# A change to a kernel

A Trainium2 kernel in Tile for eight cores. Each change is traced through the code before it is run; then its result is given, and at the end why.

## The inputs

From the reference program:

~~~python
D_MODEL = 1024
BATCH = 1
SEQ = 512
DEPTH = 1
HEAD_DIM = 64
MIX_WIDTH = D_MODEL
GROUP_WIDTH = MIX_WIDTH // 4
CONV_WIDTH = 3
POOL_WINDOWS = (2, 4, 8, 16)
POOL_GROUP = GROUP_WIDTH // len(POOL_WINDOWS)
DSA_HEADS = GROUP_WIDTH // HEAD_DIM
IDX_HEADS = 8
IDX_DIM = 64
DSA_TOPK_MAX = 256
MOBA_HEADS = GROUP_WIDTH // HEAD_DIM
MOBA_BLOCK = 256
MOBA_TOPB_MAX = 3
REL_BUCKETS = 32
REL_MAX_DIST = 128
N_ATTN_HEADS = DSA_HEADS + MOBA_HEADS
D_FF = -(-8 * D_MODEL // (3 * 256)) * 256
PLE_DIM = 256
Q_BLOCK = 128
MOBA_Q_BLOCK = 64
RMS_EPS = 1e-6
SPLIT_SIZES = (GROUP_WIDTH, GROUP_WIDTH, GROUP_WIDTH,
               GROUP_WIDTH,
               GROUP_WIDTH, GROUP_WIDTH, GROUP_WIDTH, IDX_HEADS * IDX_DIM, IDX_DIM, IDX_HEADS,
               GROUP_WIDTH, GROUP_WIDTH, GROUP_WIDTH)
IN_COLS = sum(SPLIT_SIZES)
kernel_name = "hybrid_conv_pool_dsa_moba_trunk"
_drawn_inputs = setup_float32
def setup_float32(seed: int = 0) -> dict:
    key = jax.random.key(0)
    ks = jax.random.split(key, 20)
    f32 = jnp.float32
    def nrm(k, shape, scale):
        return jax.random.normal(k, shape, f32) * scale
    def gain(k, shape):
        return 1.0 + 0.05 * jax.random.normal(k, shape, f32)
    return {
        "x": nrm(ks[0], (BATCH, SEQ, D_MODEL), 1.0),
        "p": nrm(ks[1], (DEPTH, BATCH, SEQ, PLE_DIM), 1.0),
        "rel_bias": nrm(ks[2], (N_ATTN_HEADS, REL_BUCKETS), 0.5),
        "g_mix_pre": gain(ks[3], (DEPTH, D_MODEL)),
        "w_in": nrm(ks[4], (DEPTH, D_MODEL, IN_COLS), D_MODEL ** -0.5),
        "conv_w": nrm(ks[5], (DEPTH, CONV_WIDTH, GROUP_WIDTH), CONV_WIDTH ** -0.5),
        "pool_w": nrm(ks[6], (DEPTH, len(POOL_WINDOWS), POOL_GROUP, POOL_GROUP), POOL_GROUP ** -0.5),
        "pool_scale": gain(ks[7], (DEPTH, GROUP_WIDTH)),
        "w_out": nrm(ks[8], (DEPTH, MIX_WIDTH, D_MODEL), MIX_WIDTH ** -0.5),
        "g_mix_post": gain(ks[9], (DEPTH, D_MODEL)),
        "g_ffn_pre": gain(ks[10], (DEPTH, D_MODEL)),
        "w_gate_up": nrm(ks[11], (DEPTH, D_MODEL, 2 * D_FF), D_MODEL ** -0.5),
        "w_down": nrm(ks[12], (DEPTH, D_FF, D_MODEL), D_FF ** -0.5),
        "g_ffn_post": gain(ks[13], (DEPTH, D_MODEL)),
        "g_ple": gain(ks[14], (DEPTH, D_MODEL)),
        "w_ple_gate": nrm(ks[15], (DEPTH, D_MODEL, D_MODEL), D_MODEL ** -0.5),
        "w_ple_proj": nrm(ks[16], (DEPTH, PLE_DIM, D_MODEL), PLE_DIM ** -0.5),
    }
def setup_float32(seed=0):
    import zlib
    import numpy as np
    out = dict(_drawn_inputs(seed))
    spreads = {}
    factors = {'g_ple': 23.858}
    for name, (base, spread) in spreads.items():
        noise = np.random.default_rng([zlib.crc32(name.encode()), seed]).standard_normal(out[name].shape)
        drawn = base * np.exp(spread * noise) if base else spread * noise
        out[name] = __import__('jax').numpy.asarray(drawn.astype(out[name].dtype))
    for name, factor in factors.items():
        out[name] = (out[name] * factor).astype(out[name].dtype)
    return out
def setup_inputs():
    return {k: jnp.asarray(v).astype(jnp.bfloat16) for k, v in setup_float32(0).items()}
~~~

## The kernel

This version passes the check below.

~~~python
import math
import ml_dtypes
import numpy as np
import concourse.bass as bass
from concourse import mybir
from concourse.replica_groups import get_cc_xor_peer_info
F32 = mybir.dt.float32
BF = mybir.dt.bfloat16
I32 = mybir.dt.int32
ALU = mybir.AluOpType
AF = mybir.ActivationFunctionType
AX = mybir.AxisListType.X
GRP = [list(range(8))]
NEG = -1.0e30
EPS = 1e-6
def input_shard_spec():
    return {}
def _bucket(n):
    n = np.maximum(n, 0)
    nf = np.maximum(n, 1).astype(np.float32)
    large = 16 + (np.log(nf / np.float32(16)) / np.float32(math.log(8.0)) * np.float32(16)).astype(np.int32)
    return np.where(n < 16, n, np.minimum(large, 31))
def _consts():
    bf = ml_dtypes.bfloat16
    c = {}
    i = np.arange(1024)
    d = 511 - i
    oh = np.zeros((33, 1024), np.float32)
    oh[_bucket(d), i] = 1.0
    oh[:, d < 0] = 0.0
    oh[32, d < 0] = NEG
    c["oh"] = oh.astype(bf)
    e64 = np.eye(64, dtype=np.float32)
    z = np.zeros((64, 64), np.float32)
    j64 = e64[::-1]
    j2 = np.block([[j64, z], [z, j64]])
    e0 = np.block([[e64, e64], [z, z]])
    e1 = np.block([[z, z], [e64, e64]])
    st = np.concatenate([e64, e64], 0)
    c["mats"] = np.concatenate([j2, e0, e1, st], 1).astype(bf)
    cm = np.zeros((8, 128, 256), np.float32)
    for h in range(2):
        s = 2 * np.arange(256) + h
        for k in range(8):
            t = 64 * k + np.arange(64)
            cm[k, 64 * h:64 * h + 64] = np.where(s[None] <= t[:, None], 1e-30, NEG)
    c["cm"] = cm.reshape(1024, 256).astype(bf)
    ic = np.zeros((8, 128, 2, 64), np.float32)
    for k in range(8):
        t = 64 * k + np.arange(64)
        for g, w in enumerate((2, 4, 8, 16)):
            ic[k, (g % 2) * 64:(g % 2) * 64 + 64, g // 2] = 1.0 / np.minimum(t + 1, w)
    c["ic"] = ic.reshape(1024, 128)
    return c
def kernel(tc, ins, outs):
    nc = tc.nc
    with (
        tc.sbuf_pool(name="sb", bufs=1) as P,
        tc.sbuf_pool(name="wk", bufs=2) as W,
        tc.psum_pool(name="ps", bufs=1) as PS,
        tc.tile_pool(name="dr", bufs=1, space=bass.MemoryType.DRAM) as DR,
        tc.manual_schedule(),
    ):
        _body(tc, nc, ins, outs[0], P, W, PS, DR)
def _body(tc, nc, ins, out, P, W, PS, DR):
    consts = {k: nc.inline_tensor(v, name="k_" + k) for k, v in _consts().items()}
    V, S, G, T = nc.vector, nc.scalar, nc.gpsimd, nc.tensor
    x, w_in = ins["x"][0], ins["w_in"][0]
    def bank(i, name, dt=F32):
        return PS.tile([128, 512 if dt == F32 else 1024], dt, name=name, tag=f"b{i}")
    def sb(name, shape, dt=BF, tag=None):
        return P.tile(shape, dt, name=name, tag=tag or name)
    def after(dma, inst):
        tc.add_manual_dep(dma.ins, inst.ins.name,
                          mybir.DependencyInfo(mybir.DependencyClass.Sync, mybir.DependencyReason.DATA),
                          reason="hold the load back")
    gpr = sb("gpr", [8, 128])
    S.dma_start(out=gpr[:], in_=ins["g_mix_pre"][0].rearrange("(k p) -> k p", p=128))
    relb = sb("relb", [8, 32])
    S.dma_start(out=relb[:], in_=ins["rel_bias"][:, :])
    oh = sb("oh", [33, 1024])
    S.dma_start(out=oh[:], in_=consts["oh"][:, :])
    S.preload_act_table_set("natural_log_exp_and_others")
    wkd = w_in.rearrange("(k p) f -> p k f", p=128)
    xa = sb("xa", [128, 4, 1024], tag="big0")
    for j in range(4):
        nc.sync.dma_start(out=xa[:, j, :], in_=x[128 * j:128 * j + 128, :])
    wik = sb("wik", [128, 8, 72])
    nc.sync.dma_start(out=wik[:], in_=wkd[:, :, 2304:2376])
    wiq = sb("wiq", [128, 8, 512], tag="big1")
    for q in range(4):
        nc.sync.dma_start(out=wiq[:, 2 * q:2 * q + 2], in_=wkd[:, 2 * q:2 * q + 2, 1792:2304])
    pid = nc.sync.partition_id()
    cm = sb("cm", [128, 256])
    nc.sync.dma_start(out=cm[:], in_=consts["cm"][bass.ds(pid * 128, 128), :])
    ones = sb("ones", [128, 128])
    G.memset(ones[:], 1.0)
    idt = sb("idt", [128, 128])
    G.affine_select(out=idt[:], in_=ones[:], pattern=[[-1, 128]], compare_op=ALU.is_equal, fill=0.0, base=0,
                    channel_multiplier=1)
    ident = idt[:]
    onesf = sb("onesf", [128, 128], F32)
    G.memset(onesf[:], 32.0)
    nhalf = sb("nhalf", [128, 1], F32)
    G.memset(nhalf[:], -0.5)
    qs = sb("qs", [128, 1], F32)
    G.memset(qs[:], 1.0)
    G.memset(qs[0:64], 0.125)
    zwin = sb("zwin", [128, 8, 80])
    G.memset(zwin[:, 0, 0:16], 0.0)
    eps = sb("eps", [128, 1], F32)
    G.memset(eps[:], EPS)
    ext = sb("ext", [128, 129], F32)
    G.memset(ext[:, 0:1], 3.0e38)
    bext = sb("bext", [128, 129], F32)
    G.memset(bext[:, 0:1], 3.0e38)
    relT = sb("relT", [33, 8])
    G.memset(relT[32:33, :], 1.0)
    blk = sb("blk", [128, 128])
    G.memset(blk[:], 0.0)
    for h in range(2):
        G.memset(blk[64 * h:64 * h + 64, 64 * h:64 * h + 64], 1.0)
    code = sb("code", [128, 256], I32)
    for h in range(2):
        G.iota(code[64 * h:64 * h + 64, :], pattern=[[-2, 256]], base=511 - h, channel_multiplier=0)
    gpid = G.partition_id()
    def warm(i, n):
        w = bank(i, "warm")
        for _ in range(n):
            T.matmul(w[:, 0:128], lhsT=ones[:], rhs=ones[:], start=True, stop=True)
    tpid = T.partition_id()
    own = bass.ds(tpid * 64, 64)
    warm(7, 18)
    pg = bank(4, "pg", BF)
    T.transpose(pg[:, 0:8], gpr[:], ident[0:8, 0:8])
    gp = sb("gp", [128, 8], F32)
    V.tensor_copy(out=gp[:], in_=pg[:, 0:8])
    prl = bank(6, "prl", BF)
    T.transpose(prl[0:32, 0:8], relb[:], ident[0:8, 0:8])
    S.copy(out=relT[0:32, :], in_=prl[0:32, 0:8])
    ss = sb("ss", [128, 4], F32)
    rs = sb("rs", [128, 4], F32)
    rsx = sb("rsx", [128, 4], F32)
    junk = sb("junk", [128, 1024])
    junk2 = sb("junk2", [128, 1024])
    xg = sb("xg", [128, 8, 512])
    pik = bank(5, "pik")
    PXB = ((0, 0, 0, 0, 1, 1, 2, 2), (3, 3, 3, 3, 4, 4, 7, 7))
    PXO = (0, 1, 2, 3, 0, 1, 0, 1)
    px = {}
    def sumsq(j, eng):
        if eng is V:
            V.scalar_tensor_tensor(out=junk2[:], in0=xa[:, j, :], scalar=1.0, in1=xa[:, j, :], op0=ALU.mult,
                                   op1=ALU.mult, accum_out=ss[:, j:j + 1])
        else:
            S.activation(out=junk[:], in_=xa[:, j, :], func=AF.Square, accum_out=ss[:, j:j + 1])
        G.tensor_scalar(out=ss[:, j:j + 1], in0=ss[:, j:j + 1], scalar1=1024 * EPS, scalar2=None, op0=ALU.add)
        G.tensor_tensor(out=rs[:, j:j + 1], in0=ss[:, j:j + 1], in1=nhalf[:], op=ALU.pow)
        G.tensor_scalar(out=rsx[:, j:j + 1], in0=rs[:, j:j + 1], scalar1=32.0, scalar2=None, op0=ALU.mult)
    def pxs(h, k):
        b = PXB[h][k]
        if b not in px:
            px[b] = bank(b, f"pxt{b}", BF)
        return px[b], 256 * PXO[k]
    def turn(j):
        for k in range(8):
            t, o = pxs(j // 2, k)
            o += 128 * (j % 2)
            T.transpose(t[:, o:o + 128], xa[:, j, 128 * k:128 * k + 128], ident)
    def evac(h):
        for k in range(8):
            t, o = pxs(h, k)
            src, o = t[:, o:o + 256], xg[:, k, 256 * h:256 * h + 256]
            if k < 6:
                V.tensor_scalar(out=o, in0=src, scalar1=gp[:, k:k + 1], scalar2=None, op0=ALU.mult)
            else:
                S.activation(out=o, in_=src, func=AF.Identity, scale=gp[:, k:k + 1])
    def ikmm(h):
        sl = slice(256 * h, 256 * h + 256)
        for k in range(8):
            T.matmul(pik[0:72, sl], lhsT=wik[:, k, 0:72], rhs=xg[:, k, sl], start=k == 0, stop=k == 7,
                     skip_group_check=True)
    def rbc(j):
        dg = sb(f"dg{j}", [128, 128], F32)
        V.tensor_scalar(out=dg[:], in0=ident, scalar1=rs[:, j:j + 1], scalar2=None, op0=ALU.mult)
        T.matmul(prs[:, 128 * j:128 * j + 128], lhsT=onesf[:], rhs=dg[:], start=True, stop=True)
    turn(0)
    sumsq(0, V)
    turn(1)
    sumsq(1, S)
    sumsq(2, S)
    pb = bank(6, "pb")
    for h in range(2):
        T.matmul(pb[64 * h:64 * h + 8, :], lhsT=relT[:], rhs=oh[:, 512 * h:512 * h + 512], start=True, stop=True)
    evac(0)
    turn(2)
    turn(3)
    ikmm(0)
    sumsq(3, S)
    evac(1)
    piq = [bank(2, "piqa"), bank(1, "piqb")]
    for k in range(8):
        T.matmul(pik[0:72, 256:512], lhsT=wik[:, k, 0:72], rhs=xg[:, k, 256:512], start=k == 0, stop=k == 7,
                 skip_group_check=True)
    bvs = sb("bvs", [8, 1024])
    for h in range(2):
        S.copy(out=bvs[:, 512 * h:512 * h + 512], in_=pb[64 * h:64 * h + 8, :])
    ikf = sb("ikf", [72, 512], F32)
    S.copy(out=ikf[:], in_=pik[0:72, :])
    iwT = sb("iwT", [8, 64])
    G.tensor_copy(out=iwT[:], in_=ikf[64:72, bass.ds(gpid * 64, 64)])
    prs = bank(0, "prs")
    for j in range(4):
        rbc(j)
    for k in range(8):
        for m in range(4):
            T.matmul(piq[m // 2][:, 64 * (m % 2):64 * (m % 2) + 64], lhsT=wiq[:, k, 128 * m:128 * m + 128],
                     rhs=xg[:, k, own], start=k == 0 and m % 2 == 0, stop=k == 7, skip_group_check=True)
    pwt = bank(3, "pwt", BF)
    T.transpose(pwt[0:64, 0:8], iwT[:], ident[0:8, 0:8])
    iw = sb("iw", [128, 8], F32)
    S.copy(out=iw[0:64], in_=pwt[0:64, 0:8])
    S.copy(out=iw[64:128], in_=pwt[0:64, 0:8])
    D = sb("D", [128, 4, 64])
    for h in range(2):
        sl = slice(64 * h, 64 * h + 64)
        G.tensor_tensor(out=D[sl], in0=idt[sl, sl].unsqueeze(1).to_broadcast([64, 4, 64]),
                        in1=iw[sl, h::2].unsqueeze(2).to_broadcast([64, 4, 64]), op=ALU.mult)
    warm(7, 4)
    ik = sb("ik", [64, 512])
    V.tensor_tensor(out=ik[:].rearrange("p (h i) -> p i h", h=2), in0=ikf[0:64].rearrange("p (i h) -> p i h", h=2),
                    in1=prs[0:64].rearrange("p (i h) -> p i h", h=2), op=ALU.mult)
    iq = [sb(f"iq{h}", [64, 4, 64]) for h in range(2)]
    for h in range(2):
        sl = slice(64 * h, 64 * h + 64)
        S.copy(out=iq[h][:, 0:2].rearrange("p m f -> p (m f)"), in_=piq[0][sl, 0:128])
        V.tensor_copy(out=iq[h][:, 2:4].rearrange("p m f -> p (m f)"), in_=piq[1][sl, 0:128])
    rB = sb("rB", [128, 512], F32)
    S.copy(out=rB[:], in_=prs[:])
    bvd = DR.tile([8, 1024], BF, name="bvd")
    hoff = pid * 64 + (pid >= 4) * 1096
    wqkv = sb("wqkv", [128, 8, 3, 64])
    for j in range(3):
        nc.sync.dma_start(out=wqkv[:, :, j, :], in_=wkd[:, :, bass.ds(hoff + 1024 + 256 * j, 64)])
    wz = sb("wz", [128, 8, 128])
    nc.sync.dma_start(out=wz[:], in_=wkd[:, :, bass.ds(pid * 128, 128)])
    mats = sb("mats", [128, 448])
    nc.sync.dma_start(out=mats[:], in_=consts["mats"][:, :])
    J2, E0, E1, st2 = mats[:, 0:128], mats[:, 128:256], mats[:, 256:384], mats[:, 384:448]
    xo = sb("xo", [64, 1024])
    nc.sync.dma_start(out=xo[:], in_=x[bass.ds(pid * 64, 64), :])
    ic = sb("ic", [128, 2, 64], F32)
    nc.sync.dma_start(out=ic[:].rearrange("p a b -> p (a b)"), in_=consts["ic"][bass.ds(pid * 128, 128), :])
    pown = sb("pown", [64, 256])
    nc.sync.dma_start(out=pown[:], in_=ins["p"][0, 0, bass.ds(pid * 64, 64), :])
    wo = sb("wo", [128, 8, 1024])
    wod = ins["w_out"][0].rearrange("(k p) f -> p k f", p=128)
    vecs = sb("vecs", [40, 128])
    for n, g in enumerate(("g_mix_post", "g_ffn_pre", "g_ffn_post", "g_ple")):
        nc.sync.dma_start(out=vecs[8 * n:8 * n + 8], in_=ins[g][0].rearrange("(k p) -> k p", p=128))
    nc.sync.dma_start(out=vecs[32:34], in_=ins["pool_scale"][0].rearrange("(k p) -> k p", p=128))
    nc.sync.dma_start(out=vecs[34:40], in_=ins["conv_w"][0].rearrange("w (k p) -> (w k) p", p=128))
    pw = sb("pw", [128, 2, 64])
    for h in range(2):
        nc.sync.dma_start(out=pw[64 * h:64 * h + 64], in_=ins["pool_w"][0].rearrange("(j g) c d -> g c j d", g=2)[h])
    nc.sync.dma_start(out=bvd[:], in_=bvs[:])
    wpp = sb("wpp", [128, 2, 1024])
    nc.sync.dma_start(out=wpp[:], in_=ins["w_ple_proj"][0].rearrange("(k p) f -> p k f", p=128))
    hb = sb("hb", [128, 4, 512])
    bap = bvd[:]
    for h in range(2):
        nc.sync.dma_start(out=hb[64 * h:64 * h + 64],
                          in_=bass.AP(bap.tensor, bap.offset + h * 1024 + 448 - pid * 64,
                                      [[1, 64], [2048, 4], [1, 512]]))
    psc = bank(3, "psc")
    T.matmul(psc[:, 0:256], lhsT=ident, rhs=cm[:], start=True, stop=False, skip_group_check=True)
    rls = []
    for m in range(4):
        rl = sb(f"rl{m}", [128, 512])
        for n, (i, a, b) in enumerate((((4, 0, 512),), ((7, 0, 512),), ((6, 0, 512),), ((1, 0, 256), (2, 256, 512)))[m]):
            pl = bank(i, "pl")
            for h in range(2):
                T.matmul(pl[64 * h:64 * h + 64, 0:b - a], lhsT=iq[h][:, m, :], rhs=ik[:, a:b], start=True, stop=True)
            if (m + n) % 2:
                V.tensor_scalar(out=rl[:, a:b], in0=pl[:, 0:b - a], scalar1=0.0, scalar2=None, op0=ALU.max)
            else:
                S.activation(out=rl[:, a:b], in_=pl[:, 0:b - a], func=AF.Relu)
        rls.append(rl)
    pqk = bank(5, "pqk")
    def qkmm(ks):
        for k in ks:
            T.matmul(pqk[:], lhsT=wqkv[:, k, 0:2, :], rhs=xg[:, k, :], start=k == 0, stop=k == 7)
    qkmm(range(0, 1))
    for m in range(4):
        for h in range(2):
            T.matmul(psc[64 * h:64 * h + 64, 0:256], lhsT=D[:, m, :], rhs=rls[m][:, 256 * h:256 * h + 256],
                     start=False, stop=m == 3, skip_group_check=True)
    sc = sb("sc", [128, 256], F32)
    V.scalar_tensor_tensor(out=sc[:].bitcast(I32), in0=psc[:, 0:256].bitcast(I32), scalar=-512, in1=code[:],
                           op0=ALU.bitwise_and, op1=ALU.bitwise_or)
    wrk = sb("wrk", [128, 256], F32)
    bq = sb("bq", [128, 1], F32)
    def topk(rounds, replace=True):
        for r in rounds:
            cur = sc if r == 0 else wrk
            V.max(out=ext[:, 1 + 8 * r:9 + 8 * r], in_=cur[:])
            if replace:
                V.match_replace(out=wrk[:], in_to_replace=ext[:, 1 + 8 * r:9 + 8 * r], in_values=cur[:],
                                imm_value=-3.0e38)
    kall = sb("kall", [64, 8, 512])
    qall = sb("qall", [64, 8, 64])
    vall = sb("vall", [128, 8, 4, 64])
    zr = sb("zr", [128, 8, 80])
    with tc.collective(replica_groups=GRP, shared_outs=[qall[:], kall[:], vall[:], zr[:]], sems=4) as cc:
        qkmm(range(1, 8))
        topk(range(0, 2))
        qk = sb("qk", [128, 512])
        V.scalar_tensor_tensor(out=qk[:], in0=pqk[:], scalar=qs[:], in1=rB[:], op0=ALU.mult, op1=ALU.mult)
        cc.remote_dma_broadcast_einops(kall[:], qk[64:128, :], remote_sem=cc.sems[0], repeat="R p f -> S p R f")
        cc.remote_dma_broadcast_einops(qall[:], qk[0:64, :].rearrange("p (s f) -> p s f", s=8),
                                       remote_sem=cc.sems[1], rearrange="R p S f -> S p R f")
        pv = bank(3, "pv")
        for j in range(4):
            for k in range(8):
                T.matmul(pv[:, 64 * j:64 * j + 64], lhsT=xg[:, k, 128 * j:128 * j + 128], rhs=wqkv[:, k, 2, :],
                         start=k == 0, stop=k == 7)
        vv = sb("vv", [128, 4, 64])
        for j in range(4):
            vev = S.activation(out=vv[:, j], in_=pv[:, 64 * j:64 * j + 64], func=AF.Identity, scale=rsx[:, j:j + 1])
        cc.remote_dma_broadcast_einops(vall[:], vv[:], remote_sem=cc.sems[2], repeat="R p j f -> S p R j f")
        def logits(a, p, last):
            T.matmul(a[:], lhsT=J2, rhs=hb[:, p, :], start=True, stop=False, skip_group_check=True)
            for h in range(2):
                T.matmul(a[64 * h:64 * h + 64, :], lhsT=qall[:, 2 * p + h, :], rhs=kall[:, 2 * p + h, :],
                         start=False, stop=last, skip_group_check=True)
            return a
        ppo = bank(3, "ppo", BF)
        for k in range(2):
            T.transpose(ppo[:, 64 * k:64 * k + 64], pown[:, 128 * k:128 * k + 128], ident[0:64, 0:64])
        poT = sb("poT", [128, 2, 64])
        S.copy(out=poT[:].rearrange("p k f -> p (k f)"), in_=ppo[:, 0:128])
        pvc = bank(0, "pvc", BF)
        T.transpose(pvc[:, 0:40], vecs[:], ident[0:40, 0:40])
        gv = sb("gv", [128, 40], F32)
        S.copy(out=gv[:], in_=pvc[:, 0:40])
        pxo2 = bank(7, "pxo2", BF)
        for k in range(8):
            T.transpose(pxo2[:, 64 * k:64 * k + 64], xo[:, 128 * k:128 * k + 128], ident[0:64, 0:64])
        xoT = sb("xoT", [128, 8, 64])
        S.copy(out=xoT[:], in_=pxo2[:, 0:512].rearrange("p (k f) -> p k f", k=8))
        cc.wait_inc(cc.sems[0], 16, acquire=[kall[:]])
        cc.wait_inc(cc.sems[1], 16, acquire=[qall[:]])
        a2 = logits(bank(4, "att"), 2, True)
        a3 = logits(bank(1, "att"), 3, True)
        pz = bank(2, "pz")
        for k in range(8):
            T.matmul(pz[:], lhsT=wz[:, k, :], rhs=xg[:, k, :], start=k == 0, stop=k == 7)
        zf = sb("zf", [128, 512], F32)
        S.copy(out=zf[:], in_=pz[:])
        G.tensor_tensor(out=zwin[:, :, 16:80], in0=zf[:].rearrange("p (s f) -> p s f", s=8),
                        in1=rB[:].rearrange("p (s f) -> p s f", s=8), op=ALU.mult)
        zev = G.tensor_copy(out=zwin[:, 1:8, 0:16], in_=zwin[:, 0:7, 64:80])
        cc.remote_dma_broadcast_einops(zr[:], zwin[:], remote_sem=cc.sems[3], rearrange="R p S f -> S p R f")
        ppw = bank(2, "ppw")
        for k in range(2):
            for h in range(2):
                T.matmul(ppw[64 * h:64 * h + 64, :], lhsT=poT[:, k, :], rhs=wpp[:, k, 512 * h:512 * h + 512],
                         start=k == 0, stop=k == 1, skip_group_check=True)
        pwh = sb("pwh", [128, 512])
        att = [logits(bank(5, "att"), 0, False), logits(bank(6, "att"), 1, False)]
        cc.wait_inc(cc.sems[2], 16, acquire=[vall[:]])
        cc.wait_inc(cc.sems[3], 16, acquire=[zr[:]])
    for q, g in ((3, vev), (1, zev), (0, None), (2, None)):
        d = nc.sync.dma_start(out=wo[:, 2 * q:2 * q + 2], in_=wod[:, 2 * q:2 * q + 2])
        if g is not None:
            after(d, g)
    wgu = sb("wgu", [128, 2, 8, 352])
    gud = ins["w_gate_up"][0].rearrange("(k p) f -> p k f", p=128)
    for q in range(2):
        for h in range(2):
            nc.sync.dma_start(out=wgu[:, h, 4 * q:4 * q + 4],
                              in_=gud[:, 4 * q:4 * q + 4, bass.ds(pid * 352 + 2816 * h, 352)])
    wdn = sb("wdn", [128, 3, 1024])
    wdd = ins["w_down"][0]
    nc.sync.dma_start(out=wdn[:, 0:2], in_=wdd[bass.ds(pid * 352, 256), :].rearrange("(k p) f -> p k f", p=128))
    nc.sync.dma_start(out=wdn[0:96, 2], in_=wdd[bass.ds(pid * 352 + 256, 96), :])
    def gB(n, a=0, b=8):
        return gv[:, 8 * n + a:8 * n + b].unsqueeze(2).to_broadcast([128, b - a, 64])
    yT = sb("yT", [128, 8, 64])
    st = {}
    def soft1(p, a):
        mx = W.tile([128, 1], F32, name="mx")
        V.tensor_reduce(out=mx[:], in_=a[:], axis=AX, op=ALU.max, negate=True)
        pr = W.tile([128, 512], BF, name="pr")
        sm = W.tile([128, 1], F32, name="sm")
        S.activation(out=pr[:], in_=a[:], func=AF.Exp, bias=mx[:], accum_out=sm[:])
        st[p] = pr, sm
    def av1(p, i):
        pt = bank(i, "pt", BF)
        for t in range(4):
            T.transpose(pt[:, 128 * t:128 * t + 128], st[p][0][:, 128 * t:128 * t + 128], ident)
        st[p] += (pt,)
    def cp(p, eng=None):
        ptb = W.tile([128, 4, 2, 64], BF, name="ptb")
        o = ptb[:].rearrange("p a b c -> p (a b c)")
        pt = st[p][3]
        if eng is V:
            V.tensor_copy(out=o, in_=pt[:, 0:512])
        else:
            S.copy(out=o, in_=pt[:, 0:512])
        st[p] += (ptb,)
    def inv_v(p):
        rc = W.tile([128, 1], F32, name="rc")
        V.reciprocal(out=rc[:], in_=st[p][1][:])
        sr = W.tile([128, 64], BF, name="sr")
        V.tensor_scalar(out=sr[:], in0=st2, scalar1=rc[:], scalar2=None, op0=ALU.mult)
        st[p] += (sr,)
    def inv_p(p, i):
        pc = bank(i, "pc")
        T.matmul(pc[:, 0:64], lhsT=blk[:], rhs=st[p][2][:], start=True, stop=True)
        rcb = W.tile([128, 64], F32, name="rcb")
        S.copy(out=rcb[:], in_=pc[:, 0:64])
        st[p] += (rcb,)
    def av2(p, i):
        ptb, rcb = st[p][4:]
        po = bank(i, "po")
        for t in range(4):
            for h in range(2):
                T.matmul(po[64 * h:64 * h + 64, 0:64], lhsT=vall[:, 2 * p + h, t, :], rhs=ptb[:, t, h, :],
                         start=t == 0, stop=t == 3, skip_group_check=True)
        V.tensor_tensor(out=yT[:, 4 + p, :], in0=po[:, 0:64], in1=rcb[:], op=ALU.mult)
    zh = sb("zh", [128, 2, 80], F32)
    G.tensor_tensor(out=zh[:], in0=zr[:, 2:4, :], in1=zr[:, 0:2, :], op=ALU.mult)
    s2 = sb("s2", [128, 2, 80], F32)
    G.tensor_tensor(out=s2[:, :, 1:80], in0=zr[:, 6:8, 1:80], in1=zr[:, 6:8, 0:79], op=ALU.add)
    s4 = sb("s4", [128, 2, 80], F32)
    G.tensor_tensor(out=s4[:, :, 3:80], in0=s2[:, :, 3:80], in1=s2[:, :, 1:78], op=ALU.add)
    s8 = sb("s8", [128, 80], F32)
    G.tensor_tensor(out=s8[:, 7:80], in0=s4[:, 1, 7:80], in1=s4[:, 1, 3:76], op=ALU.add)
    s16 = sb("s16", [128, 80], F32)
    G.tensor_tensor(out=s16[:, 15:80], in0=s8[:, 15:80], in1=s8[:, 7:72], op=ALU.add)
    pd = sb("pd", [128, 2, 64], F32)
    for g, s in enumerate((s2[:, 0, :], s4[:, 0, :], s8[:], s16[:])):
        sl = slice(64 * (g % 2), 64 * (g % 2) + 64)
        G.tensor_tensor(out=pd[sl, g // 2, :], in0=s[sl, 16:80], in1=ic[sl, g // 2, :], op=ALU.mult)
    pdb = sb("pdb", [128, 2, 64])
    G.tensor_tensor(out=pdb[:], in0=pd[:], in1=zr[:, 6:8, 16:80], op=ALU.subtract)
    def taps():
        for w in range(3):
            t = sb(f"ct{w}", [128, 2, 64], F32)
            for k in range(2):
                S.activation(out=t[:, k], in_=zh[:, k, 14 + w:78 + w], func=AF.Identity,
                             scale=gv[:, 34 + 2 * w + k:35 + 2 * w + k])
            ct.append(t)
        G.tensor_tensor(out=ct[0][:], in0=ct[0][:], in1=ct[1][:], op=ALU.add)
        G.tensor_tensor(out=ct[0][:], in0=ct[0][:], in1=ct[2][:], op=ALU.add)
        G.tensor_tensor(out=yT[:, 0:2, :], in0=ct[0][:], in1=zr[:, 4:6, 16:80], op=ALU.mult)
    ct = []
    topk(range(2, 6))
    soft1(2, a2)
    topk([6])
    soft1(3, a3)
    topk([7, 8, 9])
    xog = sb("xog", [128, 8, 64])
    G.tensor_tensor(out=xog[:], in0=xoT[:], in1=gB(1), op=ALU.mult)
    gg = sb("gg", [128, 16], F32)
    G.tensor_tensor(out=gg[:, 0:8], in0=gv[:, 0:8], in1=gv[:, 8:16], op=ALU.mult)
    G.tensor_tensor(out=gg[:, 8:16], in0=gv[:, 16:24], in1=gv[:, 24:32], op=ALU.mult)
    V.tensor_copy(out=bq[0:64], in_=ext[64:128, 41:42])
    V.tensor_copy(out=bq[64:128], in_=ext[0:64, 41:42])
    topk([10], False)
    flag = sb("flag", [128, 1])
    V.tensor_tensor(out=flag[:], in0=ext[:, 88:89], in1=bq[:], op=ALU.is_gt)
    ls, rc, dg, pt = {}, {}, {}, {}
    for p in (2, 3):
        ls[p] = W.tile([128, 1], F32, name="ls")
        S.activation(out=ls[p][:], in_=st[p][1][:], func=AF.Ln)
    for p in (2, 3):
        rc[p] = W.tile([128, 1], F32, name="rcm")
        S.activation(out=rc[p][:], in_=ls[p][:], func=AF.Exp, scale=-1.0)
    for p in (2, 3):
        dg[p] = W.tile([128, 128], BF, name="dgm")
        S.activation(out=dg[p][:], in_=ident, func=AF.Identity, scale=rc[p][:])
    S.mul(out=pwh[:], in_=ppw[:], mul=0.5)
    for p in (2, 3):
        pt[p] = bank(4 if p == 2 else 1, "pt")
        for t in range(4):
            T.matmul(pt[p][:, 128 * t:128 * t + 128], lhsT=st[p][0][:, 128 * t:128 * t + 128], rhs=dg[p][:], start=True,
                     stop=True)
        ptb = W.tile([128, 4, 2, 64], BF, name="ptb")
        S.copy(out=ptb[:].rearrange("p a b c -> p (a b c)"), in_=pt[p][:])
        st[p] += (ptb,)
    for p in (2, 3):
        po = bank(4 if p == 2 else 1, "po")
        for t in range(4):
            for h in range(2):
                T.matmul(po[64 * h:64 * h + 64, 0:64], lhsT=vall[:, 2 * p + h, t, :], rhs=st[p][2][:, t, h, :],
                         start=t == 0, stop=t == 3, skip_group_check=True)
        S.copy(out=yT[:, 4 + p, :], in_=po[:, 0:64])
    pmx = bank(7, "pmx")
    def wout(kt, start, stop):
        for m in range(8):
            T.matmul(pmx[:, 64 * m:64 * m + 64], lhsT=wo[:, kt, 128 * m:128 * m + 128], rhs=yT[:, kt, :],
                     start=start and m == 0, stop=stop, skip_group_check=True)
    wout(6, True, False)
    wout(7, False, False)
    warm(3, 8)
    cnt = sb("cnt", [1, 1], I32)
    pfl = bank(3, "pfl")
    T.matmul(pfl[0:1, 0:1], lhsT=flag[:], rhs=ones[:, 0:1], start=True, stop=True)
    S.copy(out=cnt[:], in_=pfl[0:1, 0:1])
    taps()
    thr = sb("thr", [128, 1], F32)
    mneg = sb("mneg", [128, 256])
    def merge(lo):
        n = 129 - 2 * lo
        V.tensor_copy(out=bext[0:64, max(lo, 1):lo + n], in_=ext[64:128, max(lo, 1):lo + n])
        V.tensor_copy(out=bext[64:128, max(lo, 1):lo + n], in_=ext[0:64, max(lo, 1):lo + n])
        mn = W.tile([128, 129], F32, name="mn")
        bx = bext[:]
        V.tensor_tensor(out=mn[:, 0:n], in0=ext[:, lo:lo + n],
                        in1=bass.AP(bx.tensor, bx.offset + 128 - lo, [list(bx.ap[0]), [-1, n]]), op=ALU.min)
        V.tensor_reduce(out=thr[:], in_=mn[:, 0:n], axis=AX, op=ALU.max)
        V.tensor_scalar(out=mneg[:], in0=sc[:], scalar1=thr[:], scalar2=NEG, op0=ALU.is_lt, op1=ALU.mult)
        for p in (0, 1):
            T.matmul(att[p][:, 0::2], lhsT=E0, rhs=mneg[:], start=False, stop=True, skip_group_check=True)
            T.matmul(att[p][:, 1::2], lhsT=E1, rhs=mneg[:], start=False, stop=True, skip_group_check=True)
    merge(40)
    more = nc.values_load(cnt[:], engines=[mybir.EngineType.DVE, mybir.EngineType.PE], min_val=0, max_val=128,
                          skip_runtime_bounds_check_because="a count of flags on 128 partitions")
    with tc.If(more > 0):
        for r in range(10, 15):
            V.match_replace(out=wrk[:], in_to_replace=ext[:, 1 + 8 * r:9 + 8 * r], in_values=wrk[:], imm_value=-3.0e38)
            V.max(out=ext[:, 9 + 8 * r:17 + 8 * r], in_=wrk[:])
        for p in (0, 1):
            logits(att[p], p, False)
        merge(0)
    soft1(0, att[0])
    soft1(1, att[1])
    def ggB(n):
        return gg[:, 8 * n:8 * n + 8].unsqueeze(2).to_broadcast([128, 8, 64])
    inv_v(0)
    av1(0, 0)
    cp(0, V)
    inv_p(0, 2)
    inv_v(1)
    av1(1, 1)
    cp(1)
    av2(0, 0)
    inv_p(1, 4)
    pp = bank(3, "pp")
    for j in range(2):
        for h in range(2):
            sl = slice(64 * h, 64 * h + 64)
            T.matmul(pp[sl, 64 * j:64 * j + 64], lhsT=pw[sl, j, :], rhs=pdb[sl, j, :], start=True, stop=True)
    av2(1, 1)
    for j in range(2):
        V.tensor_scalar(out=yT[:, 2 + j, :], in0=pp[:, 64 * j:64 * j + 64], scalar1=gv[:, 32 + j:33 + j], scalar2=None,
                        op0=ALU.mult)
    for kt in (2, 3):
        wout(kt, False, False)
    for kt in (0, 1):
        wout(kt, False, False)
    wout(4, False, False)
    wout(5, False, True)
    def rstd_mm(sq, i):
        pn = bank(i, "pn")
        for m in range(8):
            T.matmul(pn[:, 0:64], lhsT=ones[:], rhs=sq[:, m, :], start=m == 0, stop=m == 7)
        return pn
    def rstd_fin(pn, name):
        ln = W.tile([128, 64], F32, name="ln")
        S.activation(out=ln[:], in_=pn[:, 0:64], func=AF.Ln, scale=1.0 / 1024, bias=eps[:])
        rb = sb(name, [128, 64])
        S.activation(out=rb[:], in_=ln[:], func=AF.Exp, scale=-0.5)
        return rb[:].unsqueeze(1).to_broadcast([128, 8, 64])
    wC = sb("wC", [128, 8, 128])
    G.tensor_copy(out=wC[:, :, 0:96], in_=wgu[:, 0, :, 256:352])
    G.tensor_copy(out=wC[:, :, 96:128], in_=wgu[:, 1, :, 320:352])
    CH = ((0, 2), (2, 8))
    x1g = [sb(f"x1g{i}", [128, b - a, 64]) for i, (a, b) in enumerate(CH)]
    hall = [sb(f"hall{i}", [128, 8, b - a, 64]) for i, (a, b) in enumerate(CH)]
    hr = sb("hr", [128, 8, 64])
    with tc.collective(replica_groups=GRP, shared_outs=[h[:] for h in hall] + [hr[:]], sems=3) as cc:
        mix = pmx[:].rearrange("p (m f) -> p m f", m=8)
        sq = sb("sq1", [128, 8, 64])
        for h in range(2):
            S.activation(out=sq[:, 4 * h:4 * h + 4], in_=mix[:, 4 * h:4 * h + 4], func=AF.Square)
        rb = rstd_fin(rstd_mm(sq, 2), "r1")
        u = sb("u1", [128, 8, 64])
        V.tensor_tensor(out=u[:], in0=mix, in1=ggB(0), op=ALU.mult)
        warm(3, 30)
        for i, (a, b) in enumerate(CH):
            V.tensor_tensor(out=u[:, a:b], in0=u[:, a:b], in1=rb[:, a:b], op=ALU.mult)
            V.tensor_tensor(out=x1g[i][:], in0=u[:, a:b], in1=xog[:, a:b], op=ALU.add)
            cc.remote_dma_broadcast_einops(hall[i][:], x1g[i][:], remote_sem=cc.sems[i], repeat="R p k f -> S p R k f")
        t1 = sb("t1a", [128, 8, 64])
        V.tensor_tensor(out=t1[:], in0=mix, in1=gB(0), op=ALU.mult)
        V.tensor_tensor(out=t1[:], in0=t1[:], in1=rb, op=ALU.mult)
        x1 = sb("x1", [128, 8, 64])
        V.tensor_tensor(out=x1[:], in0=t1[:], in1=xoT[:], op=ALU.add)
        sq = sb("sq2", [128, 8, 64])
        S.activation(out=sq[:], in_=x1[:], func=AF.Square)
        cc.wait_inc(cc.sems[0], 16, acquire=[hall[0][:]])
        hid = sb("hid", [128, 3, 512])
        NM = (128, 128, 96)
        pC, pD = bank(0, "pC"), bank(1, "pD")
        pgu = [(bank(2 * m + 2, f"pgt{m}"), bank(2 * m + 3, f"put{m}")) for m in range(2)]
        def rest(i):
            a, b = CH[i]
            for k in range(a, b):
                T.matmul(pC[:], lhsT=wC[:, k, :], rhs=hall[i][:, :, k - a, :], start=k == 0, stop=k == 7,
                         skip_group_check=True)
            for k in range(a, b):
                for h in range(2):
                    T.matmul(pD[64 * h:64 * h + 64, 0:256], lhsT=wgu[:, 1, k, 256:320],
                             rhs=hall[i][:, 4 * h:4 * h + 4, k - a, :], start=k == 0, stop=k == 7,
                             skip_group_check=True)
        def gateup(m, i):
            a, b = CH[i]
            for h in range(2):
                for k in range(a, b):
                    T.matmul(pgu[m][h][:], lhsT=wgu[:, h, k, 128 * m:128 * m + 128],
                             rhs=hall[i][:, :, k - a, :], start=k == 0, stop=k == 7, skip_group_check=True)
        rest(0)
        gateup(0, 0)
        rb2 = rstd_fin(rstd_mm(sq, 6), "r2")
        S.preload_act_table(AF.Tanh)
        gateup(1, 0)
        cc.remote_dma_broadcast_einops(hr[:], rb2[:, 0], remote_sem=cc.sems[2], repeat="R p f -> S p R f")
        cc.wait_inc(cc.sems[1], 16, acquire=[hall[1][:]])
        cc.wait_inc(cc.sems[2], 16, acquire=[hr[:]])
    rest(1)
    for m in range(2):
        gateup(m, 1)
    hold = None
    hrf = hr[:].rearrange("p r f -> p (r f)")
    for m, n, pg_ in ((2, 96, pC), (0, 128, pgu[0][0]), (1, 128, pgu[1][0])):
        ga = W.tile([128, 512], F32, name="ga")
        V.tensor_tensor(out=ga[0:n], in0=pg_[0:n, :], in1=hrf[0:n], op=ALU.mult)
        th = W.tile([128, 512], BF, name="th")
        t = S.activation(out=th[0:n], in_=ga[0:n], func=AF.Tanh, scale=0.5)
        hold = hold or t
        gr = W.tile([128, 512], BF, name="gr")
        V.tensor_tensor(out=gr[0:n], in0=ga[0:n], in1=hrf[0:n], op=ALU.mult)
        ta = W.tile([128, 512], BF, name="ta")
        V.scalar_tensor_tensor(out=ta[0:n], in0=th[0:n], scalar=1.0, in1=gr[0:n], op0=ALU.add, op1=ALU.mult)
        for r, t, up in (((slice(0, 64), slice(0, 256), pD[0:64, 0:256]), (slice(0, 64), slice(256, 512), pD[64:128, 0:256]),
                          (slice(64, 96), slice(0, 512), pC[96:128, :])) if m == 2 else
                         ((slice(0, 128), slice(0, 512), pgu[m][1][:]),)):
            V.scalar_tensor_tensor(out=hid[r, m, t], in0=ta[r, t], scalar=0.5, in1=up, op0=ALU.mult, op1=ALU.mult)
    x1c = sb("x1c", [128, 8, 64])
    G.tensor_tensor(out=x1c[:], in0=x1[:], in1=gB(3), op=ALU.mult)
    pgd = ins["w_ple_gate"][0].rearrange("(k p) f -> p k f", p=128)
    wpg = [sb(f"wpg{q}", [128, 4, 1024], tag=f"big{q}") for q in range(2)]
    for q in range(4):
        d = nc.sync.dma_start(out=wpg[q // 2][:, 2 * (q % 2):2 * (q % 2) + 2], in_=pgd[:, 2 * q:2 * q + 2])
        if q == 0:
            after(d, hold)
    S.preload_act_table_set("natural_log_exp_and_others")
    MC = ((0, 3), (3, 5), (5, 7), (7, 8))
    fp = [sb(f"fp{c}", [128, 8, b - a, 64]) for c, (a, b) in enumerate(MC)]
    fr = [sb(f"fr{c}", [128, 8, b - a, 64]) for c, (a, b) in enumerate(MC)]
    pfs = [bank(6, "pfsa"), bank(5, "pfsb")]
    with tc.collective(replica_groups=GRP, shared_outs=[f[:] for f in fr], sems=4) as cc:
        pf = {}
        def down(m, kts):
            if m not in pf:
                pf[m] = bank((7, 0, 1, 2, 3, 7, 0, 1)[m], "pf")
            for kt in kts:
                n = NM[kt]
                T.matmul(pf[m][:], lhsT=wdn[0:n, kt, 128 * m:128 * m + 128], rhs=hid[0:n, kt, :], start=kt == 2,
                         stop=kt == 1)
        def fev(m):
            c = [i for i, (a, b) in enumerate(MC) if a <= m < b][0]
            o = fp[c][:, :, m - MC[c][0], :]
            src = pf[m][:].rearrange("p (s f) -> p s f", s=8)
            if m % 2:
                S.copy(out=o, in_=src)
            else:
                V.tensor_copy(out=o, in_=src)
            if m + 1 == MC[c][1]:
                cc.remote_dma_broadcast_einops(fr[c][:], fp[c][:], remote_sem=cc.sems[c],
                                               rearrange="R p S m f -> S p R m f")
        for m in range(5):
            down(m, (2, 0))
        for m in range(5):
            down(m, (1,))
            fev(m)
        for m in range(5, 8):
            down(m, (2, 0, 1))
            fev(m)
        for c, (a, b) in enumerate(MC):
            cc.wait_inc(cc.sems[c], 16, acquire=[fr[c][:]])
    for c, (a, b) in enumerate(MC):
        for r in range(8):
            o = 64 * (a % 5)
            T.matmul(pfs[c // 2][:, o:o + 64 * (b - a)], lhsT=ident, rhs=fr[c][:, r], start=r == 0,
                     stop=r == 7)
    sq = sb("sq4", [128, 8, 64])
    u, t1 = sb("u2", [128, 8, 64]), sb("t1b", [128, 8, 64])
    for p, (a, b) in enumerate(((0, 5), (5, 8))):
        f = pfs[p][:, 0:64 * (b - a)].rearrange("p (m f) -> p m f", f=64)
        S.activation(out=sq[:, a:b], in_=f, func=AF.Square)
        V.tensor_tensor(out=u[:, a:b], in0=f, in1=gg[:, 8 + a:8 + b].unsqueeze(2).to_broadcast([128, b - a, 64]),
                        op=ALU.mult)
        V.tensor_tensor(out=t1[:, a:b], in0=f, in1=gB(2, a, b), op=ALU.mult)
    rb = rstd_fin(rstd_mm(sq, 4), "r3")
    S.preload_act_table(AF.Tanh)
    warm(7, 26)
    V.tensor_tensor(out=t1[:], in0=t1[:], in1=rb, op=ALU.mult)
    V.tensor_tensor(out=u[:], in0=u[:], in1=rb, op=ALU.mult)
    x2 = sb("x2", [128, 8, 64])
    V.tensor_tensor(out=x2[:], in0=t1[:], in1=x1[:], op=ALU.add)
    h3 = sb("h3", [128, 8, 64])
    V.tensor_tensor(out=h3[:], in0=u[:], in1=x1c[:], op=ALU.add)
    sq3 = sb("sq3", [128, 8, 64])
    S.activation(out=sq3[:], in_=x2[:], func=AF.Square)
    pn3 = bank(3, "pn3")
    px2 = bank(4, "px2")
    ms3 = sb("ms3", [128, 1], F32)
    r3 = sb("r3", [128, 1], F32)
    def rows():
        for k in range(8):
            for h in range(2):
                T.matmul(pn3[64 * h:64 * h + 64, 0:1], lhsT=sq3[:, k, :], rhs=ones[:, 0:1], start=k == 0, stop=k == 7,
                         skip_group_check=True)
        V.tensor_scalar(out=ms3[:], in0=pn3[:, 0:1], scalar1=4.0 / 1024, scalar2=4 * EPS, op0=ALU.mult, op1=ALU.add)
        G.tensor_tensor(out=r3[:], in0=ms3[:], in1=nhalf[:], op=ALU.pow)
        for m in range(8):
            h = m // 4
            T.matmul(px2[64 * h:64 * h + 64, 128 * (m % 4):128 * (m % 4) + 128], lhsT=x2[:, m, :], rhs=ident,
                     start=True, stop=True)
    fin = [sb(f"fin{c}", [128, 256]) for c in range(2)]
    fall = [sb(f"fall{c}", [128, 8, 256]) for c in range(2)]
    for c in range(2):
        G.memset(fall[c][:], 0.0)
    od = out[0].rearrange("(r p) (h c f) -> c h p r f", p=64, h=2, c=2)
    with tc.collective(replica_groups=GRP, shared_outs=[f[:] for f in fall], sems=2) as cc:
        for c in range(2):
            sl = slice(256 * c, 256 * c + 256)
            pgl = bank(c, "pgl")
            for k in range(8):
                for h in range(2):
                    T.matmul(pgl[64 * h:64 * h + 64, 0:256], lhsT=h3[:, k, :],
                             rhs=wpg[k // 4][:, k % 4, 512 * h + 256 * c:512 * h + 256 * c + 256],
                             start=k == 0, stop=k == 7, skip_group_check=True)
                if c == 0 and k == 4:
                    rows()
            tg = W.tile([128, 256], BF, name="tg")
            S.activation(out=tg[:], in_=pgl[:, 0:256], func=AF.Tanh, scale=r3[:])
            gpw = W.tile([128, 256], F32, name="gpw")
            V.scalar_tensor_tensor(out=gpw[:], in0=tg[:], scalar=1.0, in1=pwh[:, sl], op0=ALU.add, op1=ALU.mult)
            V.tensor_tensor(out=fin[c][:], in0=gpw[:], in1=px2[:, sl], op=ALU.add)
        nc.sync.dma_start(out=od[0, 0][:, 0], in_=fin[0][0:64])
        nc.sync.dma_start(out=od[0, 1][:, 0], in_=fin[0][64:128])
        for arm in tc.SwitchCoreId([mybir.EngineType.Pool], n=128):
            me = arm.logical % 8
            if me == 0:
                cc.wait_entry_barrier(synchronizes=[f[:] for f in fall])
            for c in range(2):
                if me:
                    to = get_cc_xor_peer_info(arm.logical, me)
                    cc.remote_dma(fall[c][:, me], fin[c][:], remote_sem=cc.sems[c], pid=to.peer_pid,
                                  routing_id=to.peer_routing_id, dma_engine_mask=to.peer_dma_mask)
                else:
                    n = sum(get_cc_xor_peer_info(arm.logical + r, r).peer_dma_mask.bit_count() for r in range(1, 8))
                    cc.wait_inc(cc.sems[c], n, acquire=[fall[c][:]])
    nc.sync.dma_start(out=od[0, 0][:, 1:8], in_=fall[0][0:64, 1:8])
    nc.scalar.dma_start(out=od[0, 1][:, 1:8], in_=fall[0][64:128, 1:8])
    nc.sync.dma_start(out=od[1, 0][:, 1:8], in_=fall[1][0:64, 1:8])
    nc.scalar.dma_start(out=od[1, 1][:, 1:8], in_=fall[1][64:128, 1:8])
    nc.sync.dma_start(out=od[1, 0][:, 0], in_=fin[1][0:64])
    nc.scalar.dma_start(out=od[1, 1][:, 0], in_=fin[1][64:128])
~~~

## The check

Each version is built for the chip and then run in the instruction-level simulator with its race detector on. The run must end, and the outputs must be finite and agree with the reference within bounds. A version can fail by a data race, a semaphore race, a deadlock, NaN or inf, wrong values, a read of memory that it has not written, or a refusal by the build. The simulator fills memory that was never written with NaN and refuses most reads of bytes that still belong to an earlier tile. Tile gives a tile its slot at its first write; tiles of one tag take their slots in the order in which the code first writes them, while other ready work may be reordered; a deadlock over slots is found when the kernel is built.

## Change 1, to the kernel above

~~~diff
--- before.py
+++ after.py
@@ -244,15 +244,23 @@
         nc.sync.dma_start(out=wqkv[:, :, j, :], in_=wkd[:, :, bass.ds(hoff + 1024 + 256 * j, 64)])
     wz = sb("wz", [128, 8, 128])
     nc.sync.dma_start(out=wz[:], in_=wkd[:, :, bass.ds(pid * 128, 128)])
+    nc.sync.dma_start(out=bvd[:], in_=bvs[:])
     mats = sb("mats", [128, 448])
     nc.sync.dma_start(out=mats[:], in_=consts["mats"][:, :])
     J2, E0, E1, st2 = mats[:, 0:128], mats[:, 128:256], mats[:, 256:384], mats[:, 384:448]
     xo = sb("xo", [64, 1024])
     nc.sync.dma_start(out=xo[:], in_=x[bass.ds(pid * 64, 64), :])
+    hb = sb("hb", [128, 4, 512])
+    bap = bvd[:]
+    for h in range(2):
+        nc.sync.dma_start(out=hb[64 * h:64 * h + 64],
+                          in_=bass.AP(bap.tensor, bap.offset + h * 1024 + 448 - pid * 64,
+                                      [[1, 64], [2048, 4], [1, 512]]))
     ic = sb("ic", [128, 2, 64], F32)
     nc.sync.dma_start(out=ic[:].rearrange("p a b -> p (a b)"), in_=consts["ic"][bass.ds(pid * 128, 128), :])
     pown = sb("pown", [64, 256])
     nc.sync.dma_start(out=pown[:], in_=ins["p"][0, 0, bass.ds(pid * 64, 64), :])
+    wpp = sb("wpp", [128, 2, 1024])
     wo = sb("wo", [128, 8, 1024])
     wod = ins["w_out"][0].rearrange("(k p) f -> p k f", p=128)
     vecs = sb("vecs", [40, 128])
@@ -263,15 +271,6 @@
     pw = sb("pw", [128, 2, 64])
     for h in range(2):
         nc.sync.dma_start(out=pw[64 * h:64 * h + 64], in_=ins["pool_w"][0].rearrange("(j g) c d -> g c j d", g=2)[h])
-    nc.sync.dma_start(out=bvd[:], in_=bvs[:])
-    wpp = sb("wpp", [128, 2, 1024])
-    nc.sync.dma_start(out=wpp[:], in_=ins["w_ple_proj"][0].rearrange("(k p) f -> p k f", p=128))
-    hb = sb("hb", [128, 4, 512])
-    bap = bvd[:]
-    for h in range(2):
-        nc.sync.dma_start(out=hb[64 * h:64 * h + 64],
-                          in_=bass.AP(bap.tensor, bap.offset + h * 1024 + 448 - pid * 64,
-                                      [[1, 64], [2048, 4], [1, 512]]))
     psc = bank(3, "psc")
     T.matmul(psc[:, 0:256], lhsT=ident, rhs=cm[:], start=True, stop=False, skip_group_check=True)
     rls = []
@@ -348,10 +347,6 @@
             T.transpose(pxo2[:, 64 * k:64 * k + 64], xo[:, 128 * k:128 * k + 128], ident[0:64, 0:64])
         xoT = sb("xoT", [128, 8, 64])
         S.copy(out=xoT[:], in_=pxo2[:, 0:512].rearrange("p (k f) -> p k f", k=8))
-        cc.wait_inc(cc.sems[0], 16, acquire=[kall[:]])
-        cc.wait_inc(cc.sems[1], 16, acquire=[qall[:]])
-        a2 = logits(bank(4, "att"), 2, True)
-        a3 = logits(bank(1, "att"), 3, True)
         pz = bank(2, "pz")
         for k in range(8):
             T.matmul(pz[:], lhsT=wz[:, k, :], rhs=xg[:, k, :], start=k == 0, stop=k == 7)
@@ -361,6 +356,10 @@
                         in1=rB[:].rearrange("p (s f) -> p s f", s=8), op=ALU.mult)
         zev = G.tensor_copy(out=zwin[:, 1:8, 0:16], in_=zwin[:, 0:7, 64:80])
         cc.remote_dma_broadcast_einops(zr[:], zwin[:], remote_sem=cc.sems[3], rearrange="R p S f -> S p R f")
+        cc.wait_inc(cc.sems[0], 16, acquire=[kall[:]])
+        cc.wait_inc(cc.sems[1], 16, acquire=[qall[:]])
+        a2 = logits(bank(4, "att"), 2, True)
+        a3 = logits(bank(1, "att"), 3, True)
         ppw = bank(2, "ppw")
         for k in range(2):
             for h in range(2):
@@ -370,7 +369,8 @@
         att = [logits(bank(5, "att"), 0, False), logits(bank(6, "att"), 1, False)]
         cc.wait_inc(cc.sems[2], 16, acquire=[vall[:]])
         cc.wait_inc(cc.sems[3], 16, acquire=[zr[:]])
-    for q, g in ((3, vev), (1, zev), (0, None), (2, None)):
+    after(nc.sync.dma_start(out=wpp[:], in_=ins["w_ple_proj"][0].rearrange("(k p) f -> p k f", p=128)), vev)
+    for q, g in ((3, None), (1, zev), (0, None), (2, None)):
         d = nc.sync.dma_start(out=wo[:, 2 * q:2 * q + 2], in_=wod[:, 2 * q:2 * q + 2])
         if g is not None:
             after(d, g)
~~~

### Trace

1. The diff, hunk by hunk.
 - Hunk 1: the store `bvd[:] <- bvs[:]` moves up behind the `wz` load; the `hb` tile, `bap` and the two `hb` loads move up behind `xo`; the `wpp` tile is named earlier.
 - Hunk 2: the old places of these lines go, and the `wpp` load with them.
 - Hunk 3: the waits on `cc.sems[0]` and `cc.sems[1]`, and `a2`, `a3` (banks 4 and 1), leave their place before `pz`.
 - Hunk 4: they return after the broadcast of `zr`, before `ppw` (bank 2).
 - Hunk 5: the `wpp` load is issued after the collective block, held on `vev`; the `wo` quarter 3 loses its hold on `vev`.

2. `bvd` moved up. Its source `bvs` is written by `S.copy(out=bvs[:, 512 * h:512 * h + 512], in_=pb[...])` for h = 0, 1, well above. `bvd = DR.tile(...)` stands above `hoff`. The store follows both, and the `hb` loads follow the store in code, so Tile records the read after the write even though `bass.AP(bap.tensor, ...)` is hand-built, as before. The largest offset, for pid 0 and h = 1, is 1024 + 448 + 63 + 3·2048 + 511 = 8190, inside 8192. The smallest, for pid 7 and h = 0, is 448 − 448 = 0. Bounds are unchanged. This closes.

3. Does the sync queue stall in a cycle at the earlier store? The store waits on ScalarE copies, which wait on `pb` matmuls, which need `relT` and `oh`, loaded on the scalar queue. Nothing there needs a later sync load: `mats` and `xo` are used only after. No cycle.

4. Who reads `wpp`, and where? The kernel shows
 `ppw = bank(2, "ppw")`, then `T.matmul(ppw[64 * h:64 * h + 64, :], lhsT=poT[:, k, :], rhs=wpp[:, k, 512 * h:512 * h + 512], ...)`.
 These matmuls stand inside the first `with tc.collective` block. The only write of `wpp` is now
 `after(nc.sync.dma_start(out=wpp[:], ...), vev)`, which stands after that block closes.
 In program order the read comes before the write.

5. Could Tile still order the load first? Dependencies come from access history in trace order, so at the time of the `ppw` matmuls `wpp` has no writer. The later DMA is recorded as a write after a read and waits for the matmuls. The kernel also opens `tc.manual_schedule()`, and nothing in the printed lines turns the pair round. `vev` only sets a lower bound on the load's start; it does not put the load before the matmuls.

6. Is there another writer of those bytes under that name? `wpp = sb("wpp", [128, 2, 1024])` uses its own tag with `bufs=1`, and no memset or other DMA names it. All four (k, h) trips read it: k=0,h=0 reads columns 0–511 of `wpp[:, 0]`; k=1,h=1 reads columns 512–1023 of `wpp[:, 1]`. Every byte is unwritten at that point. Moreover, Tile gives a slot at the first write, so the read comes before `wpp` has a slot.
 The check may meet this as a read of an unwritten tile when built or simulated. NaN would follow in `ppw`, `pwh`, `gpw` and `fin`, but the cause is the read of memory never written.

7. The rest of the collective. Does moving the waits hurt? Sends of `kall` and `qall` precede both waits on every core; `zr` is sent before waiting too. Every core sends first, so no cross-core cycle. Each semaphore still has one wait of 16.

8. Banks after the move. `pz` in bank 2 follows the earlier bank-2 `pl` of m = 3, and is read by `S.copy(out=zf[:], in_=pz[:])` before `ppw` takes bank 2. `a2` in bank 4 and `a3` in bank 1 follow the same earlier users (`pl` tiles, m = 0 and m = 3). `att[0]` in bank 5 follows `pqk`, which is read by the `qk` operation. Order per tag is kept.

9. `hb` in `logits`: `T.matmul(a[:], lhsT=J2, rhs=hb[:, p, :], ...)` follows the loads. `mats` precedes as well. `zev` is still named before `after(d, g)` for q = 1, and `vev` before the `wpp` hold. `wo` quarter 3 without its hold only starts earlier; `wo` has its own tag, so nothing older lives there.

10. Weighing. The moves of `bvd`, `hb`, the waits and the logits all close. The moved `wpp` load does not: its four readers are written before its sole writer, on every schedule. The forecast is a failure by reading memory that was never written, met at the `ppw` matmuls, either as a refused read of a tile without data or through the NaN fill. A build message about the unwritten tile or a slot cycle is the less likely form.

Verdict before the run: it reads memory that it has not written, or goes out of bounds (chance of passing: 3 in 100).

### Result

The version read memory that it had not written, or went out of bounds.

~~~text
concourse.bass_interp.WorkerFailure: Worker process crashed during simulation: 2 (exit code 1), 3 (exit code 1), 4 (exit code 1), 5 (exit code 1), 6 (exit code 1), 8 (exit code 1)
Worker 2 raised RuntimeError: Attempt to read data for sbuf tensor wpp_380 (id: 52) accessed memory that's uninitialized
(The other workers' errors are in this exception's `raised`, and on stderr.)
~~~

## Trying a fix

Step 4 of the trace found this fault. Worker 2 names `wpp_380`, the tile `wpp`, as uninitialized: its only load follows its reading matmuls into `ppw`. A repair must write `wpp` before them and after `vev` exists; behind the `vall` broadcast both hold and the hold on `vev` survives.

~~~diff
--- before.py
+++ after.py
@@ -328,4 +328,5 @@
             vev = S.activation(out=vv[:, j], in_=pv[:, 64 * j:64 * j + 64], func=AF.Identity, scale=rsx[:, j:j + 1])
         cc.remote_dma_broadcast_einops(vall[:], vv[:], remote_sem=cc.sems[2], repeat="R p j f -> S p R j f")
+        after(nc.sync.dma_start(out=wpp[:], in_=ins["w_ple_proj"][0].rearrange("(k p) f -> p k f", p=128)), vev)
         def logits(a, p, last):
             T.matmul(a[:], lhsT=J2, rhs=hb[:, p, :], start=True, stop=False, skip_group_check=True)
@@ -370,5 +371,4 @@
         cc.wait_inc(cc.sems[2], 16, acquire=[vall[:]])
         cc.wait_inc(cc.sems[3], 16, acquire=[zr[:]])
-    after(nc.sync.dma_start(out=wpp[:], in_=ins["w_ple_proj"][0].rearrange("(k p) f -> p k f", p=128)), vev)
     for q, g in ((3, None), (1, zev), (0, None), (2, None)):
         d = nc.sync.dma_start(out=wo[:, 2 * q:2 * q + 2], in_=wod[:, 2 * q:2 * q + 2])
~~~

The load becomes the writer of all of `wpp` before the `ppw` matmuls, so Tile makes them wait for it. `vev` needs `xg`, `wqkv` and `rsx`, none of which needs a later sync load, so the held queue closes no cycle. Space is unchanged. The remaining risk is a plain load inside the collective block, though the last block already issues sync DMAs, or a fault hidden in the moved waits, which the trace found sound. Chance of passing: 90 in 100.

The patched version passed the check.

The pass confirms that the fault was the late load; the patch cures it and keeps the hold on `vev`, and the patched version was not run on a chip. Given up is the load's place behind the block. The cause's "must write `wpp` before them and after `vev` exists" is half false: an unheld load ahead of the block also precedes the readers; only the hold needs `vev`.

## Why change 1 failed

Tile takes dependencies from the accesses in the order in which the code makes them, so a reader waits only for writers written above it. In the first kernel the load stood before `hb`, ahead of the collective, and protected these matmuls. By the code a chip would be harmed too: it would multiply whatever SBUF held, and the result feeds `pwh`, `gpw`, `fin` and the output.

The trace in hindsight. The forecast was right. Step 4 decided it, with steps 5 and 6. Two side claims were false, and neither touches the verdict. Step 9 says that `wo` quarter 3 without its hold only starts earlier, but its load stands behind the `wpp` load on the same sync queue, whose wait on `vev` and on the `ppw` readers is made by the issuing sequencer, so in the printed order it is still held back. Step 3 calls `relT` loaded on the scalar queue, but `relb` and `oh` are what is loaded there; `relT` is filled by `G.memset` and by an `S.copy` of the transposed `relb`. The result settles step 6's doubt about the form: the program was built, and the simulator refused the read. The patched version passes with `bvd`, `hb`, the waits and the logits still moved, which supports those moves together, though none was tested alone.

To carry over. When a load is moved later to be held behind another instruction, find the first reader of its tile and check that the load is still issued above it in the code; a manual hold on the load does not make earlier-written readers wait.
